# Rank-table matmuls and their DVE evacuation moved behind the first expert block's gate/up product, with TensorE filler matmuls in the routing phase

A Trainium2 kernel in raw Bass, reviewed for correctness before it was run.

## The reference

~~~python
import jax, jax.numpy as jnp
from jax import lax
import numpy as np
D_MODEL = 1024
BATCH = 1
SEQ = 256
DEPTH = 1
DEC_BATCH = 1
DEC_SEQ = 512
PAST_LEN = 128
GRID_W = 64
N_MEM = 256
ATT_HEADS = 8
ATT_KV_HEADS = 2
HEAD_DIM = 64
ATT_WIDTH = ATT_HEADS * HEAD_DIM
KV_WIDTH = ATT_KV_HEADS * HEAD_DIM
Q_BLOCK = 128
ROPE_THETA = 10000.0
ROPE_AXIS_DIM = HEAD_DIM // 2
CONV_WIDTH = D_MODEL - ATT_WIDTH
CONV_KSIZE = 31
MIX_WIDTH = ATT_WIDTH + CONV_WIDTH
IN_WIDTH = ATT_WIDTH + 2 * KV_WIDTH + 2 * CONV_WIDTH
MEM_HEADS = 4
MEM_HEAD_DIM = D_MODEL // MEM_HEADS
N_GROUPS = 4
EXPERTS_PER_GROUP = 8
N_EXPERTS = N_GROUPS * EXPERTS_PER_GROUP
TOP_K = 2
D_EXPERT = 256
LN_EPS = 1e-5
RMS_EPS = 1e-6
DEEPNORM_ALPHA = (2.0 * DEPTH) ** 0.25
DEEPNORM_BETA = (8.0 * DEPTH) ** -0.25
kernel_name = 'hybrid_bidir_encoder_gqa_conformer_hmoe'
def _layer_norm(x, g, b):
    xf = x.astype(jnp.float32)
    mu = jnp.mean(xf, -1, keepdims=True)
    var = jnp.mean(jnp.square(xf - mu), -1, keepdims=True)
    return ((xf - mu) * lax.rsqrt(var + LN_EPS) * g + b).astype(x.dtype)
def _rms_norm(x, g):
    xf = x.astype(jnp.float32)
    return (xf * lax.rsqrt(jnp.mean(xf * xf, -1, keepdims=True) + RMS_EPS) * g).astype(x.dtype)
def _axial_rope_tables(n_tok):
    rows = n_tok // GRID_W
    row = jnp.repeat(jnp.arange(rows, dtype=jnp.float32), GRID_W)
    col = jnp.tile(jnp.arange(GRID_W, dtype=jnp.float32), rows)
    inv_freq = ROPE_THETA ** (-jnp.arange(0, ROPE_AXIS_DIM, 2, dtype=jnp.float32) / ROPE_AXIS_DIM)
    ang = jnp.concatenate([row[:, None] * inv_freq, col[:, None] * inv_freq], -1)
    return jnp.cos(ang), jnp.sin(ang)
def _apply_rope(x, cos, sin):
    xf = x.astype(jnp.float32).reshape(x.shape[:-1] + (HEAD_DIM // 2, 2))
    x0, x1 = xf[..., 0], xf[..., 1]
    c, s = cos[None, :, None, :], sin[None, :, None, :]
    out = jnp.stack([x0 * c - x1 * s, x0 * s + x1 * c], -1)
    return out.reshape(x.shape).astype(x.dtype)
def _blocked_gqa(q, k, v):
    b, s = q.shape[:2]
    rep = ATT_HEADS // ATT_KV_HEADS
    nblk = s // Q_BLOCK
    qb = q.reshape(b, nblk, Q_BLOCK, ATT_KV_HEADS, rep, HEAD_DIM).transpose(1, 0, 2, 3, 4, 5)
    scale = HEAD_DIM ** -0.5
    def one_block(q_blk):
        sc = jnp.einsum('bqhgd,bkhd->bhgqk', q_blk, k, preferred_element_type=jnp.float32) * scale
        p = jax.nn.softmax(sc, axis=-1).astype(v.dtype)
        return jnp.einsum('bhgqk,bkhd->bqhgd', p, v)
    out = lax.map(one_block, qb)
    return out.transpose(1, 0, 2, 3, 4, 5).reshape(b, s, ATT_WIDTH)
def _depthwise_conv(u, w, bias):
    pad = CONV_KSIZE // 2
    out = lax.conv_general_dilated(u, w[:, None, :], window_strides=(1,), padding=[(pad, pad)],
                                   dimension_numbers=('NWC', 'WIO', 'NWC'), feature_group_count=CONV_WIDTH)
    return out + bias
def _parallel_mixer(h, cos, sin, w_in, q_g, k_g, conv_w, conv_b, cln_g, cln_b, w_out):
    b, s, _ = h.shape
    z = h @ w_in
    i1 = ATT_WIDTH
    i2 = i1 + KV_WIDTH
    i3 = i2 + KV_WIDTH
    i4 = i3 + CONV_WIDTH
    q, k, v, a, gate = jnp.split(z, [i1, i2, i3, i4], axis=-1)
    q = _apply_rope(_rms_norm(q.reshape(b, s, ATT_HEADS, HEAD_DIM), q_g), cos, sin)
    k = _apply_rope(_rms_norm(k.reshape(b, s, ATT_KV_HEADS, HEAD_DIM), k_g), cos, sin)
    v = v.reshape(b, s, ATT_KV_HEADS, HEAD_DIM)
    att = _blocked_gqa(q, k, v)
    u = a * jax.nn.sigmoid(gate)
    u = jax.nn.silu(_layer_norm(_depthwise_conv(u, conv_w, conv_b), cln_g, cln_b))
    return jnp.concatenate([att, u], -1) @ w_out
def _memory_xattn(h, mem, w_q, w_k, w_v, w_o):
    b, s, _ = h.shape
    m = mem.shape[1]
    q = (h @ w_q).reshape(b, s, MEM_HEADS, MEM_HEAD_DIM)
    k = (mem @ w_k).reshape(b, m, MEM_HEADS, MEM_HEAD_DIM)
    v = (mem @ w_v).reshape(b, m, MEM_HEADS, MEM_HEAD_DIM)
    sc = jnp.einsum('bqhd,bkhd->bhqk', q, k, preferred_element_type=jnp.float32) * (MEM_HEAD_DIM ** -0.5)
    p = jax.nn.softmax(sc, axis=-1).astype(v.dtype)
    o = jnp.einsum('bhqk,bkhd->bqhd', p, v).reshape(b, s, D_MODEL)
    return o @ w_o
def _hier_moe(h, w_rg, b_rg, w_re, b_re, w_gate, w_up, w_down):
    b, s, d = h.shape
    t = h.reshape(b * s, d)
    g_logits = (t @ w_rg).astype(jnp.float32) + b_rg
    g_prob = jax.nn.softmax(g_logits, axis=-1)
    grp_1h = jax.nn.one_hot(jnp.argmax(g_logits, -1), N_GROUPS, dtype=jnp.float32)
    p_grp = jnp.sum(g_prob * grp_1h, -1, keepdims=True)
    e_logits = jnp.einsum('td,gde->tge', t, w_re).astype(jnp.float32) + b_re
    e_logits = jnp.einsum('tg,tge->te', grp_1h, e_logits)
    top_v, top_i = lax.top_k(e_logits, TOP_K)
    top_w = jax.nn.softmax(top_v, axis=-1) * p_grp
    within = jnp.sum(jax.nn.one_hot(top_i, EXPERTS_PER_GROUP, dtype=jnp.float32) * top_w[..., None], 1)
    comb = (grp_1h[:, :, None] * within[:, None, :]).reshape(-1, N_EXPERTS).astype(t.dtype)
    y = jnp.zeros_like(t)
    for e in range(N_EXPERTS):
        he = jax.nn.silu(t @ w_gate[e]) * (t @ w_up[e])
        y = y + comb[:, e:e + 1] * (he @ w_down[e])
    return y.reshape(b, s, d)
def _encoder(x, mem, ln_in_g, ln_in_b, ln_mem_g, ln_mem_b, w_in, q_norm_g, k_norm_g, conv_w, conv_b,
             conv_ln_g, conv_ln_b, w_mix_out, ln1_g, ln1_b, w_cq, w_ck, w_cv, w_co, ln2_g, ln2_b,
             w_router_g, b_router_g, w_router_e, b_router_e, w_e_gate, w_e_up, w_e_down, ln3_g, ln3_b):
    cos, sin = _axial_rope_tables(x.shape[1])
    h = _layer_norm(x, ln_in_g, ln_in_b)
    m = _layer_norm(mem, ln_mem_g, ln_mem_b)
    for l in range(DEPTH):
        mix = _parallel_mixer(h, cos, sin, w_in[l], q_norm_g[l], k_norm_g[l], conv_w[l], conv_b[l],
                              conv_ln_g[l], conv_ln_b[l], w_mix_out[l])
        h = _layer_norm(DEEPNORM_ALPHA * h + mix, ln1_g[l], ln1_b[l])
        xa = _memory_xattn(h, m, w_cq[l], w_ck[l], w_cv[l], w_co[l])
        h = _layer_norm(DEEPNORM_ALPHA * h + xa, ln2_g[l], ln2_b[l])
        ff = _hier_moe(h, w_router_g[l], b_router_g[l], w_router_e[l], b_router_e[l],
                       w_e_gate[l], w_e_up[l], w_e_down[l])
        h = _layer_norm(DEEPNORM_ALPHA * h + ff, ln3_g[l], ln3_b[l])
    return h
def setup_inputs(seed: int = 0) -> dict:
    key = jax.random.key(seed)
    ks = iter(jax.random.split(key, 40))
    f32 = jnp.float32
    def nrm(shape, scale):
        return jax.random.normal(next(ks), shape, f32) * scale
    def gain(shape):
        return 1.0 + nrm(shape, 0.02)
    d = D_MODEL
    col_scale = jnp.concatenate([
        jnp.ones((ATT_WIDTH + KV_WIDTH,), f32),
        jnp.full((KV_WIDTH + 2 * CONV_WIDTH,), DEEPNORM_BETA, f32)])
    return {
        'x_prompt': nrm((BATCH, SEQ, d), 1.0),
        'x_sample': nrm((DEC_BATCH, DEC_SEQ, d), 1.0),
        'mem_prompt': nrm((BATCH, N_MEM, d), 1.0),
        'mem_sample': nrm((DEC_BATCH, N_MEM, d), 1.0),
        'ln_in_g': gain((d,)),
        'ln_in_b': nrm((d,), 0.02),
        'ln_mem_g': gain((d,)),
        'ln_mem_b': nrm((d,), 0.02),
        'w_in': nrm((DEPTH, d, IN_WIDTH), d ** -0.5) * col_scale,
        'q_norm_g': gain((DEPTH, HEAD_DIM)),
        'k_norm_g': gain((DEPTH, HEAD_DIM)),
        'conv_w': nrm((DEPTH, CONV_KSIZE, CONV_WIDTH), CONV_KSIZE ** -0.5),
        'conv_b': nrm((DEPTH, CONV_WIDTH), 0.02),
        'conv_ln_g': gain((DEPTH, CONV_WIDTH)),
        'conv_ln_b': nrm((DEPTH, CONV_WIDTH), 0.02),
        'w_mix_out': nrm((DEPTH, MIX_WIDTH, d), MIX_WIDTH ** -0.5 * DEEPNORM_BETA),
        'ln1_g': gain((DEPTH, d)),
        'ln1_b': nrm((DEPTH, d), 0.02),
        'w_cq': nrm((DEPTH, d, d), d ** -0.5),
        'w_ck': nrm((DEPTH, d, d), d ** -0.5),
        'w_cv': nrm((DEPTH, d, d), d ** -0.5 * DEEPNORM_BETA),
        'w_co': nrm((DEPTH, d, d), d ** -0.5 * DEEPNORM_BETA),
        'ln2_g': gain((DEPTH, d)),
        'ln2_b': nrm((DEPTH, d), 0.02),
        'w_router_g': nrm((DEPTH, d, N_GROUPS), d ** -0.5),
        'b_router_g': nrm((DEPTH, N_GROUPS), 0.01),
        'w_router_e': nrm((DEPTH, N_GROUPS, d, EXPERTS_PER_GROUP), d ** -0.5),
        'b_router_e': nrm((DEPTH, N_GROUPS, EXPERTS_PER_GROUP), 0.01),
        'w_e_gate': nrm((DEPTH, N_EXPERTS, d, D_EXPERT), d ** -0.5),
        'w_e_up': nrm((DEPTH, N_EXPERTS, d, D_EXPERT), d ** -0.5 * DEEPNORM_BETA),
        'w_e_down': nrm((DEPTH, N_EXPERTS, D_EXPERT, d), D_EXPERT ** -0.5 * DEEPNORM_BETA),
        'ln3_g': gain((DEPTH, d)),
        'ln3_b': nrm((DEPTH, d), 0.02),
    }
def reference(x_prompt, x_sample, mem_prompt, mem_sample, ln_in_g, ln_in_b, ln_mem_g, ln_mem_b, w_in,
              q_norm_g, k_norm_g, conv_w, conv_b, conv_ln_g, conv_ln_b, w_mix_out, ln1_g, ln1_b,
              w_cq, w_ck, w_cv, w_co, ln2_g, ln2_b, w_router_g, b_router_g, w_router_e, b_router_e,
              w_e_gate, w_e_up, w_e_down, ln3_g, ln3_b):
    y_prompt = _encoder(x_prompt, mem_prompt, ln_in_g, ln_in_b, ln_mem_g, ln_mem_b, w_in, q_norm_g, k_norm_g,
                        conv_w, conv_b, conv_ln_g, conv_ln_b, w_mix_out, ln1_g, ln1_b, w_cq, w_ck, w_cv, w_co,
                        ln2_g, ln2_b, w_router_g, b_router_g, w_router_e, b_router_e, w_e_gate, w_e_up,
                        w_e_down, ln3_g, ln3_b)
    y_sample = _encoder(x_sample, mem_sample, ln_in_g, ln_in_b, ln_mem_g, ln_mem_b, w_in, q_norm_g, k_norm_g,
                        conv_w, conv_b, conv_ln_g, conv_ln_b, w_mix_out, ln1_g, ln1_b, w_cq, w_ck, w_cv, w_co,
                        ln2_g, ln2_b, w_router_g, b_router_g, w_router_e, b_router_e, w_e_gate, w_e_up,
                        w_e_down, ln3_g, ln3_b)
    return (y_prompt, y_sample)
_drawn_inputs = setup_inputs
def setup_inputs(seed=0):
    import zlib
    import numpy as np
    out = dict(_drawn_inputs(seed))
    spreads = {}
    factors = {'ln_mem_g': 8.0,
     'ln_mem_b': 7.531,
     'q_norm_g': 8.0,
     'k_norm_g': 8.0,
     'conv_b': 3.79,
     'conv_ln_g': 7.765,
     'conv_ln_b': 8.0,
     'ln1_b': 2.706,
     'ln2_b': 2.683,
     'b_router_g': 33.434,
     'b_router_e': 32.056,
     'ln3_g': 8.387,
     'ln3_b': 7.935}
    for name, (base, spread) in spreads.items():
        noise = np.random.default_rng([zlib.crc32(name.encode()), seed]).standard_normal(out[name].shape)
        drawn = base * np.exp(spread * noise) if base else spread * noise
        out[name] = __import__('jax').numpy.asarray(drawn.astype(out[name].dtype))
    for name, factor in factors.items():
        out[name] = (out[name] * factor).astype(out[name].dtype)
    return out
~~~

## The kernel before

This version passed the check below.

Parts that the change does not touch are left out, as marked.

~~~python
from contextlib import ExitStack
import concourse.bass as bass
from concourse import mybir
F32 = mybir.dt.float32
BF16 = mybir.dt.bfloat16
I32 = mybir.dt.int32
U32 = mybir.dt.uint32
ALU = mybir.AluOpType
ACT = mybir.ActivationFunctionType
AX = mybir.AxisListType
P = 128
D = 1024
KC = D // P
SEQS = ((0, 256), (256, 512))
T = sum(n for _, n in SEQS)
NT = T // P
TILES = [(s, i) for s, (t0, n) in enumerate(SEQS) for i in range(t0 // P, (t0 + n) // P)]
HEADS, KV_HEADS, HD = 8, 2, 64
PAIRS = HEADS // KV_HEADS
NQK = HEADS + KV_HEADS
CONV, TAPS = 512, 31
PAD = TAPS // 2
CC = CONV // P
UW = T + 4 * PAD
AW = UW - 2 * PAD
CONV_AT = tuple(t0 + 2 * PAD * s for s, (t0, n) in enumerate(SEQS))
N_MEM = 256
MT = len(SEQS) * N_MEM // P
MHEADS, MHD = 4, 256
GROUPS, EPG = 4, 8
NE = GROUPS * EPG
FE = 256
NR = GROUPS + NE
LN_EPS, RMS_EPS = 1e-5, 1e-6
ALPHA = 2.0 ** 0.25
C = P
BLOCKS = T // C
FIXED = 6
RANK_CAP = (256,) * 2 + (128,) * 6 + (64,) * 24
MIX = "BPMPMPMPBPMPMPMPP"
GU_SLOTS, D_SLOTS = 6, 4
LIST = 16
BIG = 4095
ABSENT = 4096
SLOT = KC * 512
# ... lines 46 to 69 left out
SELF, CROSS = self_units(), cross_units()
QKV_ORDER = [("q", 0), ("q", 1), ("kv", 0), ("kv", 1)] + [(what, i) for i in range(2, NT) for what in ("q", "kv")]
S_AHEAD = 3
STEPS = len(SELF) // 2
GQ = 2 * P
QKT_AT = {3: (2, 3), 6: (4, 5)}
CK_AT = {0: (0, 1), 1: (2, 3)} | {k: (n + 4,) for n, k in enumerate((2, 3, 4, 5, 6, 7, 8, 10, 11, 13, 14, 15))}
MIX_AT = {18 + n: n for n in range(8)}
MEAN_AT, VAR_AT = 9, 12
SILU_AT = {VAR_AT + 3: (0, 1), VAR_AT + 4: (2, 3)}
TERMS = ("P1", "P2", "P6", "P7", "P4", "P5", "P3")
CQ_CHUNKS = KC // 2
CO_PAIRS = 2
MIX_TERMS = [(a, term) for a in range(2) for term in TERMS[:2]] + [(a, term) for a in range(2) for term in TERMS[2:]]
WARM = 24
CO_WEIGHTS_AT = {10: 0, 12: 1, 14: 2, 16: 3}
TH = T // 2
# ... lines 87 to 101 left out
EXPERT_BLOCKS, RANK_AT = expert_blocks()
NSB = len(EXPERT_BLOCKS)
# ... lines 104 to 106 left out
LAST_BLOCK = {n: max(j for j in range(NSB) if n in experts_of(j)) for n in range(NE)}
# ... lines 108 to 200 left out
def encoder(nc, x, mem, w_slabs, lnp, ln_cols, rope_cos, rope_sin, q_gain, k_gain, cpar_dram, w_router, b_router,
# ... lines 202 to 204 left out
    h2_dram = nc.dram_tensor("h2_rows", [T, D], F32).ap()
    pair_dram = nc.dram_tensor("pair_rows", [2 * T, D], F32).ap()
    table_dram = nc.dram_tensor("slot_table", [T * NE, 2], I32).ap()
    with ExitStack() as ctx:
        def sb(name, shape, dt=F32):
            return ctx.enter_context(nc.sbuf_tensor(name, shape, dt))
        def sem(name):
            return ctx.enter_context(nc.semaphore(name))
        ps = ctx.enter_context(nc.psum_tensor("ps", [P, 8, 512], F32))
# ... lines 214 to 285 left out
        PTP = [hT[:, 2048 * n:2048 * (n + 1)].rearrange("p (h k t) -> p h k t", h=2, k=4) for n in range(2)]
        sprob = [hT[:, 4096 + 512 * n:4096 + 512 * (n + 1)] for n in range(4)]
        PT = [early[:, 2048 * n:2048 * (n + 1)].rearrange("p (k t) -> p k t", k=4) for n in range(2)]
        prob = [memx[:, 512 * n:512 * (n + 1)] for n in range(4)]
# ... lines 290 to 293 left out
        wd = [scr[:, 4096:6144], ringf[:, 4096:6144], ringf[:, 6144:8192], cat[:, 4096:6144]]
        xg = [hT[:, D * n:D * (n + 1)] for n in range(2)]
        xT = [hT[:, D * (2 + n):D * (3 + n)].rearrange("p (k t) -> p k t", k=KC) for n in range(2)]
        yo = [hT[:, D * (4 + n):D * (5 + n)] for n in range(2)]
        act_g = [memx[:, 256 * n:256 * (n + 1)] for n in range(2)]
        hid = [memx[:, 512 + 256 * n:512 + 256 * (n + 1)] for n in range(2)]
        hidT = [memx[:, 1024 + 256 * n:1024 + 256 * (n + 1)].rearrange("p (k t) -> p k t", k=2) for n in range(2)]
        prow = [(cat if n % 2 == 0 else scr)[:, D * (n // 2):D * (n // 2 + 1)] for n in range(2 * NT)]
        hot = [[hT[:, 4096 + 384 * n:4096 + 384 * (n + 1)].bitcast(BF16).rearrange("p (t r) -> p t r", t=NT)
                for n in (2 * m, 2 * m + 1)] for m in range(2)]
        ident = sb("ident", [P, P])
        ones = sb("ones", [P, P])
        ones_c = sb("ones_c", [P, P])
        before = sb("before", [P, P])
# ... lines 308 to 359 left out
        held = [rv(NT * 3 * NE // 2).bitcast(BF16).rearrange("p (t a e) -> p t a e", t=NT, a=3) for _ in range(2)]
        rankf = [rv(NT), rv(NT)]
        keyr, beats, at_rank, atcap = rv(NE), rv(NE), rv(NE), rv(NE)
        capB = rv(P)
# ... lines 364 to 368 left out
        capr = rv(NE, of="late")
        slotf, belowf = rv(NT, of="late"), rv(NT, of="late")
        cnt, keyc, rnk, capc, excess, blocksc, base = (rv(1, of="late") for _ in range(7))
        more = rv(BLOCKS, of="late")
# ... lines 373 to 402 left out
        tabs_ready = sem("tabs_ready")
        conv_sq, conv_norm, conv_out = sem("conv_sq"), sem("conv_norm"), sem("conv_out")
        part_added, chan_sum, sq_halved, sq_sum = sem("part_added"), sem("chan_sum"), sem("sq_halved"), sem("sq_sum")
        max_ready, inv_ready, prob_ready = sem("max_ready"), sem("inv_ready"), sem("prob_ready")
        h2_stored, route_exp, route_const, route_dve = sem("h2_stored"), sem("route_exp"), sem("route_const"), sem("route_dve")
        table_init, slots_ready, table_done, tab_in = sem("table_init"), sem("slots_ready"), sem("table_done"), sem("tab_in")
        counts_in, ctl_ready = sem("counts_in"), sem("ctl_ready")
        wgu_in = [sem(f"wgu_in{n}") for n in range(GU_SLOTS)]
        wd_in = [sem(f"wd_in{n}") for n in range(D_SLOTS)]
        rows_in = [sem(f"rows_in{n}") for n in range(2)]
        rows_out = [sem(f"rows_out{n}") for n in range(2)]
        gidx_ready, sidx_ready, index_seen = sem("gidx_ready"), sem("sidx_ready"), sem("index_seen")
        rowsT_full, rowsT_a, rowsT_d = sem("rowsT_full"), sem("rowsT_a"), sem("rowsT_d")
        gu_full, silu_done, hid_ready, down_full, yo_a, yo_d = (
            sem(n) for n in ("gu_full", "silu_done", "hid_ready", "down_full", "yo_a", "yo_d"))
        hidT_full, hidT_done = sem("hidT_full"), sem("hidT_done")
        order_ready, ranked, scratch_done = sem("order_ready"), sem("ranked"), sem("scratch_done")
        low_ready = sem("low_ready")
        hot_ready, tabs_done = sem("hot_ready"), sem("tabs_done")
        prow_in = [sem(f"prow_in{n}") for n in range(2 * NT)]
        summed = sem("summed")
        prow_used, y_out, scaled = sem("prow_used"), sem("y_out"), sem("scaled")
        block = ctx.enter_context(nc.Block())
        def full(eng, key):
            b, n = place[key]
            eng.wait_ge(bank_full[b], n + 1)
            return ps[:, b, :]
        def was_read(eng, key):
            b, n = place[key]
            eng.wait_ge(bank_free[b], n + 1)
        def later(n):
            return not isinstance(n, int) or n >= 1
        def free(key):
            return bank_free[place[key][0]]
        slab_last = {"a": ("a", CC - 1, 1), "g": ("g", CC - 1, 1), "q": ("q", NT - 1), "kv": ("kv", NT - 1)}
        for j in range(2):
            slab_last |= {f"mix{j}": (("mx", 0, "P5"), ("mx", 1, "P3"))[j], f"ck{j}": ("ck", 4 * j + 3), f"cv{j}": ("cv", "P4", MT // 2 - 1),
# ... lines 440 to 446 left out
        LN_X = list(range(NT))
        LN_M = [LN_X[-1] + 1 + i for i in range(MT)]
# ... lines 449 to 451 left out
        SHORT = (LN_2[-1], LN_3[-1])
        FOLD = LN_X + LN_M
# ... lines 454 to 460 left out
        def _(sp):
# ... lines 462 to 485 left out
            for n in range(2):
                sp.dma_start(chunks(ring[:, n, :])[:, :, 0:P],
                             chunks(w_slabs[n][1], True)[:, :, 0:P]).then_inc(first_in, 16)
            for i in range(2, NT):
                sp.dma_start(hres[:, i, :], x[i * P:(i + 1) * P, :]).then_inc(x_in[i], 16)
# ... lines 491 to 493 left out
            for n in range(2):
                sp.dma_start(chunks(ring[:, n, :])[:, :, P:512],
                             chunks(w_slabs[n][1], True)[:, :, P:512]).then_inc(slab_in[n], 16)
            for i in range(2):
                sp.dma_start(mrow[i], mem[i * P:(i + 1) * P, :]).then_inc(mem_in[i], 16)
# ... lines 499 to 547 left out
            load_gu(4, 4)
            sp.wait_ge(scratch_done, 1)
            load_gu(5, 5)
            sp.wait_ge(order_ready, 1)
# ... lines 552 to 587 left out
        def gb_wait(eng, n):
            if n in LN_1:
                eng.wait_ge(gb1_in, 32)
            else:
                eng.wait_ge(gb_in, 32 * (1 + [n in ns for ns in (LN_2, LN_3)].index(True)))
        def pool_coef(pool, n, link):
            pool.wait_ge(ln_stats, n + 1)
# ... lines 595 to 639 left out
        def _(pool):
# ... lines 641 to 646 left out
            link(g.memset(mhalf[:, :], -0.5))
            g.memset(ones[:, :], 1.0).then_inc(const_pool, 1)
            g.memset(ident[:, :], 0.0).then_inc(const_pool, 1)
            g.memset(ones_c[:, :], 1.0 / CONV).then_inc(const_pool, 1)
            g.memset(epsv[:, :], LN_EPS).then_inc(const_pool, 1)
            pool.wait_ge(const_pool, 4)
            g.affine_select(out=ident[:, :], in_=ident[:, :], compare_op=ALU.not_equal, fill=1.0, base=0,
                            pattern=[[-1, P]], channel_multiplier=1).then_inc(const_pool, 1)
            g.affine_select(out=before[:, :], in_=ones[:, :], compare_op=ALU.is_gt, fill=0.0, base=0,
                            pattern=[[1, P]], channel_multiplier=-1).then_inc(const_pool, 1)
            pool.wait_ge(const_pool, 6)
            g.tensor_copy(ones_h[:, :], ones[:, :]).then_inc(route_const, 1)
            g.tensor_copy(before_h[:, :], before[:, :]).then_inc(route_const, 1)
            g.memset(upad, 0.0).then_inc(const_ready, 1)
# ... lines 661 to 667 left out
            def residual_rows(tiles):
                pool.wait_ge(xgb_in, 32)
                for i in tiles:
                    full(pool, ("hT", 0, i, 0))
                    full(pool, ("hT", 0, i, 1))
                    link(g.tensor_tensor(hres[:, i, :], hres[:, i, :], xgb[:, 0, :], ALU.mult))
                    g.tensor_tensor(hres[:, i, :], hres[:, i, :], xgb[:, 1, :], ALU.add).then_inc(resid_done, 1)
# ... lines 675 to 687 left out
            for tabx, gi in ((qtab, 0), (ktab, 1)):
# ... lines 689 to 691 left out
                link(g.tensor_scalar(tabx[:, 1, :, 0:HD:2], tabx[:, 1, :, 0:HD:2], -1.0, None, ALU.mult))
            pool.sem_inc(tabs_ready, 1)
            norms(LN_M[2:MT])
            def factors(i):
# ... lines 696 to 726 left out
            for a, st in ((desc, (-1, EPG, EPG)), (eiota, (1, NE, 0)), (thr, (C, BLOCKS, 0)),
                          (bcol, (NE, BLOCKS, -BLOCKS * NE)), (riota[1], (1, P, 0)), (riota[2], (1, P, P)),
                          (krow, (-1, NE, NE - 1))):
                g.iota(a, pattern=[[st[0], st[1]]], base=st[2], channel_multiplier=0,
                       allow_small_or_imprecise_dtypes=True).then_inc(route_const, 1)
            g.iota(riotaD.rearrange("p (h r) -> p h r", h=2), pattern=[[0, 2], [1, P // 2]], base=0, channel_multiplier=0,
                   allow_small_or_imprecise_dtypes=True).then_inc(route_const, 1)
            g.iota(jb, pattern=[[-1, BLOCKS], [1, LIST]], base=0, channel_multiplier=0,
                   allow_small_or_imprecise_dtypes=True).then_inc(route_const, 1)
            g.iota(ecol, pattern=[[0, 1]], base=0, channel_multiplier=1,
                   allow_small_or_imprecise_dtypes=True).then_inc(route_const, 1)
            g.iota(kcol, pattern=[[0, 1]], base=NE - 1, channel_multiplier=-1,
                   allow_small_or_imprecise_dtypes=True).then_inc(route_const, 1)
            for a, row1 in ((tilef[0], 0), (tilef[1], T)):
                g.iota(a, pattern=[[P, NT], [row1, 2]], base=-ABSENT, channel_multiplier=0,
                       allow_small_or_imprecise_dtypes=True).then_inc(route_const, 1)
            for r0, r1 in ((0, 2), (2, 8), (8, NE)):
                g.memset(caprank[:, r0:r1], float(RANK_CAP[r0])).then_inc(route_const, 1)
# ... lines 745 to 750 left out
            def row_index(j, k, dst, signal):
# ... lines 752 to 759 left out
                pool.wait_ge(signal, j + 1)
                pool.sem_inc(index_seen, 1)
            def expert(n):
                if n < FIXED:
# ... lines 764 to 777 left out
            def scatter(j):
                if j >= 2:
                    pool.wait_ge(rows_out[j % 2], 16 * (j // 2))
                row_index(j, 1, sidx[j % 2], sidx_ready)
                pool.wait_ge(yo_a, j + 1)
                pool.wait_ge(yo_d, j + 1)
                rows_from(j % 2)
            def col(c):
                return tab[:, bass.ds(2 * c, 1)], tab[:, bass.ds(2 * c + 1, 1)]
            pool.wait_ge(route_dve, 5)
            for k in range(2):
                g.tensor_scalar(held[k][:, :, 0, :], pick[k].rearrange("p t g e -> p t (g e)"), ecol, None,
                                ALU.mult).then_inc(low_ready, 1)
            pool.wait_ge(h2_stored, 16 * NT)
            pool.wait_ge(tabs_done, 1)
            full(pool, ("co", NT - 1, 1))
            gather(0)
            gather(1)
            pool.wait_ge(tabs_done, 3)
            pool.wait_ge(order_ready, 1)
            for m in range(NSB):
                if m + 2 < NSB:
                    gather(m + 2)
                if m >= 1:
                    scatter(m - 1)
            scatter(NSB - 1)
            pool.wait_ge(ctl_ready, 1)
            for b in range(2):
                pool.wait_ge(rows_out[b], 16 * (NSB // 2))
            n_over = pool.value_load(ctl[0:1, 0:1], min_val=0, max_val=LIST)
            with pool.If(n_over > 0):
                pool.wait_ge(table_init, 16)
                for k in range(2):
                    pool.wait_ge(slots_ready, k + 1)
                    for i in range(NT):
                        g.indirect_dma_start(table_dram, bass.IndirectOffsetOnAxis(ap=slots[:, k, i:i + 1], axis=0),
                                             tvals[:, i, k, :], None, bounds_check=T * NE - 1,
# ... lines 815 to 819 left out
                with pool.Fori(0, LIST // 2) as i:
                    with pool.If(2 * i < n_over):
                        cs = [pool.value_load(ctl[0:1, bass.ds(1 + LIST + 2 * i + b, 1)], min_val=0,
                                              max_val=BLOCKS * NE) for b in range(2)]
                        for b in range(2):
                            pool.wait_ge(rowsT_full, NSB + 2 * i)
                            g.tensor_copy(gidx[b][:, :], col(cs[b])[0]).then_inc(gidx_ready, 1)
                            pool.wait_ge(gidx_ready, NSB + 2 * i + b + 1)
                            pool.sem_inc(index_seen, 1)
                            rows_to(b)
                        for b in range(2):
# ... lines 831 to 833 left out
                            pool.wait_ge(yo_d, NSB + 2 * i + b + 1)
                            pool.sem_inc(index_seen, 1)
                            rows_from(b)
                        for b in range(2):
                            pool.wait_ge(rows_out[b], 16 * (NSB // 2 + 1 + i))
            pool.sem_inc(prow_used, 1)
            norms(LN_3)
        @block.scalar
        def _(act):
# ... lines 843 to 849 left out
            def rows_T(layer, i):
                for j in range(2):
                    key = ("hT", layer, i, j)
                    bank = full(act, key)
                    dst = (catv if layer == 2 else hTv)[:, 4 * j:4 * j + 4, i * P:(i + 1) * P]
                    a.activation(dst, bank.rearrange("p (k t) -> p k t", k=4), ACT.Copy).then_inc(free(key), 1)
            def first_T(i):
                key = ("hT", 0, i, 0)
                bank = full(act, key)
                act.wait_ge(lncol_in, 16)
# ... lines 860 to 927 left out
            def exps(kind, units, u0):
# ... lines 929 to 937 left out
                for u, (n, s, h, i, width) in enumerate(units):
# ... lines 939 to 945 left out
                    key = (kind + "S", u)
                    a.activation(prob[u % 4][:, 0:width], ps[:, place[key][0], 0:width], ACT.Exp,
                                 bias=nmax[:, u % 4:u % 4 + 1],
                                 accum_out=rsum[:, u % 4:u % 4 + 1]).then_inc(free(key), 1)
# ... lines 950 to 1058 left out
            def block_act(j, b):
                act.wait_ge(gu_full, j + 1)
                if not isinstance(j, int) or j >= 2:
                    act.wait_ge(hid_ready, j - 1)
                a.activation(act_g[b], ps[:, b, 0:FE], ACT.Silu).then_inc(silu_done, 1)
            def block_act_out(j, b, uses):
                act.wait_ge(down_full, j + 1)
                if later(uses):
                    act.wait_ge(rows_out[b], 16 * uses)
                a.activation(yo[b][:, 0:512], ps[:, 2, :], ACT.Copy).then_inc(yo_a, 1)
            block_act_T(0, 0)
            for m in range(NSB):
# ... lines 1071 to 1087 left out
        def _(dve):
# ... lines 1089 to 1142 left out
            def rotate(i):
# ... lines 1144 to 1148 left out
                A, B = rtmp
# ... lines 1150 to 1196 left out
            def softmax(kind, units, u0):
# ... lines 1198 to 1209 left out
                for u, (n, s, h, i, width) in enumerate(units):
# ... lines 1211 to 1213 left out
                    v.tensor_reduce(nmax[:, u % 4:u % 4 + 1], bank[:, 0:width], AX.X, ALU.max,
                                    negate=True).then_inc(max_ready, 1)
                    if u >= 1:
                        inverse(u - 1)
# ... lines 1218 to 1224 left out
            def pair_max(k):
# ... lines 1226 to 1231 left out
                v.tensor_reduce(nmax[:, c:c + 2], ps[:, b:b + 2, 0:width], AX.X, ALU.max,
                                negate=True).then_inc(max_ready, 1)
            def pair_inverse(k):
                c = 2 * (k % 2)
# ... lines 1236 to 1568 left out
            was_read(dve, "rank")
            def spread(m):
                for k in range(2):
                    if m > 1:
                        full(dve, "firstD")
                    v.tensor_tensor(hot[m % 2][k], along(riota[m], P), over(rankf[k], P), ALU.is_equal).then_inc(hot_ready, 1)
            def tabled(m):
                first = full(dve, ("firstD", "firstA", "firstB")[m])
                def table(n, p0, p1):
                    return v.scalar_tensor_tensor(
                        out=tabs[p0:p1, n, :].rearrange("p (a e) -> p a e", a=2),
                        in0=first[p0:p1, NE:3 * NE].rearrange("p (a e) -> p a e", a=2), scalar=float(ABSENT),
                        in1=low[p0:p1].rearrange("p (a e) -> p a e", a=1).to_broadcast([p1 - p0, 2, NE]),
                        op0=ALU.add, op1=ALU.add)
                link(v.tensor_copy(low, first[:, 0:NE]))
                if m == 0:
                    table(0, 0, 64)
                    table(1, 64, P).then_inc(tabs_done, 1)
                    return
                table(1 + m, 0, P).then_inc(tabs_done, 1)
            for k in range(2):
                link(v.tensor_tensor(rkp, ranks, pk[k], ALU.mult))
                link(v.tensor_reduce(rankf[k], rkp, AX.X, ALU.add))
            spread(0)
            bank = full(dve, "count")
            link(v.tensor_copy(cnt[0:NE], bank[0:NE, 0:1]))
            link(v.scalar_tensor_tensor(out=keyc[0:NE], in0=cnt[0:NE], scalar=float(NE), in1=kcol[0:NE],
                                        op0=ALU.mult, op1=ALU.add))
            bank = full(dve, "counts")
            link(v.scalar_tensor_tensor(out=keyr[0:NE], in0=bank[0:NE, 0:NE], scalar=float(NE), in1=krow[0:NE],
                                        op0=ALU.mult, op1=ALU.add))
            tabled(0)
            link(v.tensor_scalar(beats[0:NE], keyr[0:NE], keyc[0:NE], None, ALU.is_gt))
            link(v.tensor_reduce(rnk[0:NE], beats[0:NE], AX.X, ALU.add))
            v.tensor_scalar(at_rank[0:NE], eiota[0:NE], rnk[0:NE], None, ALU.is_equal).then_inc(ranked, 1)
            dve.wait_ge(ranked, 1)
            link(v.tensor_tensor(atcap[0:NE], at_rank[0:NE], caprank[0:NE], ALU.mult))
            link(v.tensor_reduce(capc[0:NE], atcap[0:NE], AX.X, ALU.add))
            v.tensor_scalar(capB[0:NE], ones[0:NE], capc[0:NE], None, ALU.mult).then_inc(ranked, 1)
            spread(1)
            bank = full(dve, "order")
            v.tensor_copy(ctl[:, 1 + 2 * LIST:1 + 2 * LIST + NE], bank[0:1, 0:NE]).then_inc(order_ready, 1)
            bank = full(dve, "caps")
            v.tensor_copy(capr, bank[:, 0:NE])
            tabled(1)
            spread(2)
            tabled(2)
            v.tensor_copy(belowf, rankf[0]).then_inc(scratch_done, 1)
            def late_slots():
                dve.wait_ge(scratch_done, 1)
                link(v.tensor_tensor(ranks, ranks, along(capr, NE), ALU.subtract))
                link(v.scalar_tensor_tensor(out=ranks, in0=ranks, scalar=float(NE), in1=along(eiota, NE),
                                            op0=ALU.mult, op1=ALU.add))
                for k in range(2):
                    link(v.tensor_tensor(rkp, ranks, pk[k], ALU.mult))
                    link(v.tensor_reduce(slotf, rkp, AX.X, ALU.add))
                    link(v.tensor_scalar(belowf, slotf, 0.0, 1.0e5, ALU.is_lt, ALU.mult))
                    link(v.tensor_tensor(slotf, slotf, belowf, ALU.add))
                    v.tensor_copy(slots[:, k, :], slotf).then_inc(slots_ready, 1)
                    dve.wait_ge(slots_ready, k + 1)
                link(v.tensor_tensor(excess[0:NE], cnt[0:NE], capc[0:NE], ALU.subtract))
                link(v.tensor_scalar(more[0:NE], thr[0:NE], excess[0:NE], None, ALU.is_lt))
                v.tensor_reduce(blocksc[0:NE], more[0:NE], AX.X, ALU.add).then_inc(counts_in, 1)
            def late_weights():
                dve.wait_ge(route_exp, 2)
                link(v.tensor_reduce(gsum, gex, AX.X, ALU.add))
# ... lines 1635 to 1662 left out
            def block_dve_T(j, b):
                dve.wait_ge(rowsT_full, j + 1)
                v.tensor_copy(xT[b][:, 4:8, :], ps[:, 5, :].rearrange("p (k t) -> p k t", k=4)).then_inc(rowsT_d, 1)
            def block_dve_hT(j, b):
                dve.wait_ge(hidT_full, j + 1)
                v.tensor_copy(hidT[b], ps[:, 6, 0:2 * P].rearrange("p (k t) -> p k t", k=2)).then_inc(hidT_done, 1)
            def block_dve(j, b):
                dve.wait_ge(silu_done, j + 1)
                v.tensor_tensor(hid[b], act_g[b], ps[:, b, FE:2 * FE], ALU.mult).then_inc(hid_ready, 1)
            def block_dve_out(j, b, uses):
                dve.wait_ge(down_full, j + 1)
                if later(uses):
                    dve.wait_ge(rows_out[b], 16 * uses)
                v.tensor_copy(yo[b][:, 512:1024], ps[:, 3, :]).then_inc(yo_d, 1)
            block_dve_T(0, 0)
            for m in range(NSB):
                if m >= 1:
                    block_dve_hT(m - 1, (m - 1) % 2)
                block_dve(m, m % 2)
                if m + 1 < NSB:
                    block_dve_T(m + 1, (m + 1) % 2)
                if m >= 1:
                    block_dve_out(m - 1, (m - 1) % 2, (m - 1) // 2)
                if m == 0:
                    late_slots()
                elif m == 1:
                    late_weights()
                elif m == 2:
                    late_list()
            block_dve_hT(NSB - 1, (NSB - 1) % 2)
            block_dve_out(NSB - 1, (NSB - 1) % 2, (NSB - 1) // 2)
            dve.wait_ge(ctl_ready, 1)
            n_over = dve.value_load(ctl[0:1, 0:1], min_val=0, max_val=LIST)
            with dve.Fori(0, LIST // 2) as i:
                with dve.If(2 * i < n_over):
                    for b in range(2):
                        block_dve_T(NSB + 2 * i + b, b)
                        block_dve(NSB + 2 * i + b, b)
# ... lines 1701 to 1721 left out
        def _(pe):
            t = nc.tensor
            def claim(key):
                b, n = place[key]
                if n:
                    pe.wait_ge(bank_free[b], n)
                return ps[:, b, :]
            def done(key, last):
                last.then_inc(bank_full[place[key][0]], 1)
            def slab(name):
                w = w_slabs[slab_names.index(name)][1].shape[1]
# ... lines 1733 to 1738 left out
            def rows_T(layer, i, rows, n):
# ... lines 1740 to 1743 left out
                for j in range(2):
                    key = ("mT", i, j) if layer == "m" else ("hT", layer, i, j)
                    bank = claim(key)
                    for c in range(4):
# ... lines 1748 to 1750 left out
            def gates(c, s):
                t0, length = SEQS[s]
                for name, w in (("a", wa), ("g", wg)):
                    last = product((name, c, s), lambda k: k[:, 0:length], lambda k: w[:, k, c * P:(c + 1) * P],
                                   lambda k: hTv[:, k, t0:t0 + length])
                    done((name, c, s), last)
            def warm(times):
                for _ in range(times):
                    t.matmul(ps[:, 0, 0:P], ones[:, :], ones[:, :], start=True, stop=True)
            pe.wait_ge(const_pool, 1)
            warm(WARM)
# ... lines 1762 to 1765 left out
            for j in range(2):
                was_read(pe, ("hT", 0, 1, j))
            wa, wg = (ring[:, n, :].rearrange("p (k c) -> p k c", k=KC) for n in range(2))
            pe.wait_ge(first_in, 32)
# ... lines 1770 to 1772 left out
            for j in range(2):
                was_read(pe, ("hT", 0, NT - 1, j))
            gates(0, 1)
            wa, wg = slab("a"), slab("g")
# ... lines 1777 to 1995 left out
            for j in range(2):
                was_read(pe, ("hT", 1, MT - 2, j))
            slab_wait(pe, "cq0")
            def cq_term(term, w, rows):
# ... lines 2000 to 2025 left out
            def route(i):
                for j in range(2):
                    was_read(pe, ("hT", 2, i, j))
                for k in range(KC):
                    last = t.matmul(logits[:, i * NR:(i + 1) * NR], catv[:, k, i * P:(i + 1) * P], wr[:, k, :],
# ... lines 2031 to 2056 left out
                co_term(a, "P5", coS["S1"], coT["T1"])
                pe.wait_ge(co_combined, 8 + 6 * a)
                co_term(a, "P3", coS["S4"], coB[1][1])
            h2_T(1)
            for i in range(2 * CO_PAIRS, NT):
                for j in range(2):
                    last = product(("co", i, j), lambda k: k, lambda k: hTv[:, k, i * P:(i + 1) * P],
                                   lambda k: wo[j][:, k, :])
                    done(("co", i, j), last)
                    if j == 0:
                        route(i - 4)
                h2_T(i - 2)
            route(2)
            h2_T(NT - 2)
            route(3)
            route(4)
            h2_T(NT - 1)
            done("route", route(NT - 1))
            pe.wait_ge(route_dve, 4)
            bank = claim("rank")
            t.matmul(bank[:, 0:NT * NE], before_h[:, :], both.rearrange("p t e -> p (t e)"), start=True, stop=False)
            for i in range(NT - 1):
                m = NT - 1 - i
                last = t.matmul(bank[:, (i + 1) * NE:NT * NE].rearrange("p (t e) -> p t e", t=m), ones_h[:, :],
                                both[:, i:i + 1, :].to_broadcast([P, m, NE]), start=False, stop=(m == 1))
            done("rank", last)
            def first(m):
                key = ("firstD", "firstA", "firstB")[m]
                bank = claim(key)
                if m == 0:
                    pe.wait_ge(low_ready, 2)
                for k in range(2):
                    pe.wait_ge(hot_ready, 2 * m + k + 1)
                    for i in range(NT):
                        last = t.matmul(bank[:, 0:3 * NE], hot[m % 2][k][:, i, :],
                                        held[k][:, i, :, :].rearrange("p a e -> p (a e)"),
                                        start=(k == 0 and i == 0), stop=(k == 1 and i == NT - 1))
                done(key, last)
            bank = claim("count")
            for i in range(NT):
                last = t.matmul(bank[0:NE, 0:1], both[:, i, :], ones_h[:, 0:1], start=(i == 0), stop=(i == NT - 1))
            done("count", last)
            bank = claim("counts")
            for i in range(NT):
                last = t.matmul(bank[0:NE, 0:NE], ones_h[:, 0:NE], both[:, i, :], start=(i == 0), stop=(i == NT - 1))
            done("counts", last)
            first(0)
            pe.wait_ge(ranked, 1)
            bank = claim("order")
            last = t.matmul(bank[0:1, 0:NE], ecol[0:NE], at_rank[0:NE], start=True, stop=True)
            done("order", last)
            pe.wait_ge(ranked, 2)
            bank = claim("caps")
            last = t.matmul(bank[:, 0:NE], capB[0:NE], ident[0:NE, 0:NE], start=True, stop=True)
            done("caps", last)
            first(1)
            first(2)
            def late_base():
                pe.wait_ge(counts_in, 1)
                last = t.matmul(ps[0:NE, 7, 0:1], before[0:NE, 0:NE], blocksc[0:NE], start=True, stop=True)
                done("base", last)
            def late_list():
                pe.wait_ge(counts_in, 2)
                w = BLOCKS * LIST
                hits = hitm[0:NE].rearrange("p b j -> p (b j)")
                t.matmul(ps[0:1, 7, 0:w], ecol[0:NE], hits, start=True, stop=True)
                last = t.matmul(ps[0:1, 7, w:2 * w], ones[0:NE, 0:1], hits, start=True, stop=True)
                done("list", last)
            def block_T(j, b, uses):
                pe.wait_ge(rows_in[b], 16 * (uses + 1))
                if not isinstance(j, int) or j >= 1:
                    pe.wait_ge(rowsT_a, j)
                    pe.wait_ge(rowsT_d, j)
                for c in range(KC):
                    last = t.transpose(ps[:, 4 + c // 4, c % 4 * P:(c % 4 + 1) * P], xg[b][:, c:D:KC],
                                       ident[:, :])
                last.then_inc(rowsT_full, 1)
            def gu_out(h0, h1, b):
                return ps[h0:h1, b, :].rearrange("p (m f) -> p m f", m=2)
            def gu_of(slot, k):
                return wgu[slot].rearrange("p (m k f) -> p m k f", m=2, k=KC)[:, :, k, :]
# ... lines 2138 to 2154 left out
            def block_hT(j, b):
# ... lines 2156 to 2158 left out
                for k in range(2):
                    last = t.transpose(ps[:, 6, k * P:(k + 1) * P], hid[b][:, k:FE:2], ident[:, :])
                last.then_inc(hidT_full, 1)
            def block_down(j):
                b = j % 2
                pe.wait_ge(hidT_done, j + 1)
                for n in experts_of(j):
                    pe.wait_ge(wd_in[n % D_SLOTS], 16 * (n // D_SLOTS + 1))
                if j >= 1:
                    pe.wait_ge(yo_a, j)
                    pe.wait_ge(yo_d, j)
                pair = EXPERT_BLOCKS[j][0] == "pair"
                for n in range(2):
                    for k in range(2):
                        for h, x in enumerate(experts_of(j)):
                            w = wd[x % D_SLOTS].rearrange("p (k f) -> p k f", k=2)
                            h0, h1 = (64 * h, 64 * h + 64) if pair else (0, P)
                            last = t.matmul(ps[h0:h1, 2 + n, :], hidT[b][:, k, h0:h1], w[:, k, n * 512:(n + 1) * 512],
                                            start=(k == 0), stop=(k == 1))
                last.then_inc(down_full, 1)
            block_T(0, 0, 0)
            for m in range(NSB):
                block_gu(m)
                if m >= 1:
                    block_hT(m - 1, (m - 1) % 2)
                if m + 1 < NSB:
                    block_T(m + 1, (m + 1) % 2, (m + 1) // 2)
                if m >= 1:
                    block_down(m - 1)
                if m == 1:
                    late_base()
                elif m == 2:
                    late_list()
            block_hT(NSB - 1, (NSB - 1) % 2)
            block_down(NSB - 1)
            pe.wait_ge(ctl_ready, 1)
            n_over = pe.value_load(ctl[0:1, 0:1], min_val=0, max_val=LIST)
            with pe.Fori(0, LIST // 2) as i:
                with pe.If(2 * i < n_over):
                    for b in range(2):
                        j = NSB + 2 * i + b
                        block_T(j, b, NSB // 2 + i)
# ... lines 2201 to 2213 left out
                        for n in range(2):
                            for k in range(2):
                                last = t.matmul(ps[:, 2 + n, :], hidT[b][:, k, :], w[:, k, n * 512:(n + 1) * 512],
                                                start=(k == 0), stop=(k == 1))
                        last.then_inc(down_full, 1)
# ... lines 2219 to 2226 left out
def kernel(**inputs):
# ... lines 2228 to 2250 left out
    d = {k: nc.dram_tensor(k, v.shape, mybir.dt.from_np(v.dtype), kind="ExternalInput").ap() for k, v in arrays.items()}
    y = nc.dram_tensor("y", (T, D), F32, kind="ExternalOutput").ap()
# ... lines 2253 to 2260 left out
~~~

## The change

The change gets the first expert block started sooner. The two later rank tables (`firstA`, `firstB`) are computed after `block_gu(0)` and evacuated after `block_dve(0, 0)`, since the first gathers need only the `firstD` table. A new semaphore `two_gathered` holds the DVE's `spread(1)` and `spread(2)` until Pool has issued `gather(0)` and `gather(1)`. Dependency-free `filler` matmuls keep TensorE clocked up while it waits on the routing arithmetic.

~~~diff
--- before.py
+++ after.py
@@ -417,9 +417,9 @@
             sem(n) for n in ("gu_full", "silu_done", "hid_ready", "down_full", "yo_a", "yo_d"))
         hidT_full, hidT_done = sem("hidT_full"), sem("hidT_done")
         order_ready, ranked, scratch_done = sem("order_ready"), sem("ranked"), sem("scratch_done")
         low_ready = sem("low_ready")
-        hot_ready, tabs_done = sem("hot_ready"), sem("tabs_done")
+        hot_ready, tabs_done, two_gathered = sem("hot_ready"), sem("tabs_done"), sem("two_gathered")
         prow_in = [sem(f"prow_in{n}") for n in range(2 * NT)]
         summed = sem("summed")
         prow_used, y_out, scaled = sem("prow_used"), sem("y_out"), sem("scaled")
         block = ctx.enter_context(nc.Block())
@@ -792,8 +792,9 @@
             pool.wait_ge(tabs_done, 1)
             full(pool, ("co", NT - 1, 1))
             gather(0)
             gather(1)
+            pool.sem_inc(two_gathered, 1)
             pool.wait_ge(tabs_done, 3)
             pool.wait_ge(order_ready, 1)
             for m in range(NSB):
                 if m + 2 < NSB:
@@ -1604,17 +1605,15 @@
             dve.wait_ge(ranked, 1)
             link(v.tensor_tensor(atcap[0:NE], at_rank[0:NE], caprank[0:NE], ALU.mult))
             link(v.tensor_reduce(capc[0:NE], atcap[0:NE], AX.X, ALU.add))
             v.tensor_scalar(capB[0:NE], ones[0:NE], capc[0:NE], None, ALU.mult).then_inc(ranked, 1)
-            spread(1)
             bank = full(dve, "order")
             v.tensor_copy(ctl[:, 1 + 2 * LIST:1 + 2 * LIST + NE], bank[0:1, 0:NE]).then_inc(order_ready, 1)
             bank = full(dve, "caps")
             v.tensor_copy(capr, bank[:, 0:NE])
-            tabled(1)
+            dve.wait_ge(two_gathered, 1)
+            spread(1)
             spread(2)
-            tabled(2)
-            v.tensor_copy(belowf, rankf[0]).then_inc(scratch_done, 1)
             def late_slots():
                 dve.wait_ge(scratch_done, 1)
                 link(v.tensor_tensor(ranks, ranks, along(capr, NE), ALU.subtract))
                 link(v.scalar_tensor_tensor(out=ranks, in0=ranks, scalar=float(NE), in1=along(eiota, NE),
@@ -1678,8 +1677,12 @@
             for m in range(NSB):
                 if m >= 1:
                     block_dve_hT(m - 1, (m - 1) % 2)
                 block_dve(m, m % 2)
+                if m == 0:
+                    tabled(1)
+                    tabled(2)
+                    v.tensor_copy(belowf, rankf[0]).then_inc(scratch_done, 1)
                 if m + 1 < NSB:
                     block_dve_T(m + 1, (m + 1) % 2)
                 if m >= 1:
                     block_dve_out(m - 1, (m - 1) % 2, (m - 1) // 2)
@@ -2071,8 +2074,13 @@
             route(3)
             route(4)
             h2_T(NT - 1)
             done("route", route(NT - 1))
+            def filler(times):
+                b = place[("hT", 2, NT - 1, 1)][0]
+                for _ in range(times):
+                    t.matmul(ps[:, b, 0:P], ones[:, :], ones[:, :], start=True, stop=True)
+            filler(26)
             pe.wait_ge(route_dve, 4)
             bank = claim("rank")
             t.matmul(bank[:, 0:NT * NE], before_h[:, :], both.rearrange("p t e -> p (t e)"), start=True, stop=False)
             for i in range(NT - 1):
@@ -2099,19 +2107,20 @@
             bank = claim("counts")
             for i in range(NT):
                 last = t.matmul(bank[0:NE, 0:NE], ones_h[:, 0:NE], both[:, i, :], start=(i == 0), stop=(i == NT - 1))
             done("counts", last)
+            filler(12)
             first(0)
+            filler(5)
             pe.wait_ge(ranked, 1)
             bank = claim("order")
             last = t.matmul(bank[0:1, 0:NE], ecol[0:NE], at_rank[0:NE], start=True, stop=True)
             done("order", last)
             pe.wait_ge(ranked, 2)
             bank = claim("caps")
             last = t.matmul(bank[:, 0:NE], capB[0:NE], ident[0:NE, 0:NE], start=True, stop=True)
             done("caps", last)
-            first(1)
-            first(2)
+            filler(12)
             def late_base():
                 pe.wait_ge(counts_in, 1)
                 last = t.matmul(ps[0:NE, 7, 0:1], before[0:NE, 0:NE], blocksc[0:NE], start=True, stop=True)
                 done("base", last)
@@ -2178,8 +2187,11 @@
                 last.then_inc(down_full, 1)
             block_T(0, 0, 0)
             for m in range(NSB):
                 block_gu(m)
+                if m == 0:
+                    first(1)
+                    first(2)
                 if m >= 1:
                     block_hT(m - 1, (m - 1) % 2)
                 if m + 1 < NSB:
                     block_T(m + 1, (m + 1) % 2, (m + 1) // 2)
~~~

## The check

The check is the build for the chip, then a run in the instruction-level simulator with its race detector on. The run must end, and the outputs must be finite and agree with the reference within bounds. The ways it can end:

A. it passes
B. a data race: two accesses to the same memory (SBUF, PSUM or DRAM) that nothing orders, a PSUM bank conflict among them
C. a semaphore race: a wait that different increments can meet, or an increment or clear that is not ordered with a wait and can change what the wait sees
D. deadlock or hang: instructions wait on each other for ever, whether the build finds the cycle, the simulator stops, or the run times out
E. NaN or inf turns up in an output or on the way
F. wrong values: finite, but they differ from the reference by more than the check allows
G. a read of memory that was never written or still holds another tile's data, or an access out of bounds
H. the build refuses the kernel: no space, an operand or instruction that the hardware rules do not allow, or a check of the builder such as low-precision accumulation
I. the chip stops the program with an error

## The review, before the run

**Waits and cycles.** DVE stops at `dve.wait_ge(two_gathered, 1)`. Pool raises it after `gather(0)` and `gather(1)`, which need `tabs_done` 1, and `tabled(0)` comes earlier in DVE order. PE then runs `block_T(0)`, `block_gu(0)`, `first(1)` and `first(2)`. The two table products need `hot_ready` 3–4 and 5–6, which both spreads raise before `block_dve_T(0, 0)`.

DVE's `tabled(1)` and `tabled(2)` then bring `tabs_done` to 3. That releases Pool for `gather(2)`, which PE first needs at `block_T(2)` in trip m=1. `scratch_done` still has one increment. It gates `load_gu(5,5)`, and a pair block 0 needs only weight slots 0 and 1. No cycle appears.

**hot buffers.** `hot` occupies `hT[4096:5632]`, clear of `xg` (0:2048) and `xT` (2048:4096), but it overlaps `yo`. The first `yo` write waits for `down_full` 1, and `block_down(0)` follows `first(2)` in PE order. `spread(2)` rewrites `hot[0]` only after `full(dve, "firstD")`. Safe.

**Scratch lifetime.** `held`, `low` and `rankf` now live through block 0. `scratch_done` still follows `tabled(2)`, so the slot-5 load stays ordered. `late_slots` still waits for it, which also covers `capr`. The scratch must not share `memx[0:1536]` with `act_g`, `hid` and `hidT`. The gate on slot 5 alone suggests it does not.

**low.** `table(2, 0, P)` reads `low`, and `tabled(2)` then rewrites it with only a `firstB` wait between. Before, `first(2)` needed `spread(2)`, which followed `tabled(1)`, so a semaphore chain covered this. Now only DVE order does. It is write-after-read on one in-order engine. The Trainium skill's VectorE page says the next op starts only once the pipe empties. The documented hazard there is read-after-write, which `link` covers.

**Filler bank.** `filler` writes the bank of `("hT", 2, NT - 1, 1)` without a claim. `route(NT-1)` has already run `was_read` on it, so the old reader is finished. Later use is the question. `count`, `counts`, `firstD`, `order`, `caps`, `firstA` and `firstB` show no increment of `bank_free`, so they must sit in seven different banks for `claim` to pass. The filler is harmless if its bank belongs to `firstA` or `firstB`, whose writes now follow every filler, or to no later key. A rotating allocator would give that.

**Block banks: least trust.** The old order made PE wait for `hot_ready` 6 before `block_T(0)`. That also ordered it after DVE's reads of `order` and `caps`. Now `block_T(0)` writes banks 4 and 5 after only `rows_in[0]`, which carries `tabs_done` 1. `count`, `counts` and `firstD` are covered by that; `order` and `caps` are not.

So `order` and `caps` must lie outside banks 4 and 5. `firstA` must avoid 0, 4 and 5, and `firstB` must avoid 0, where `block_gu(0)` is still being read. The old version already kept `firstB` out of 4 and 5. Banks 1, 2, 3, 6 and 7 are safe for the tables: `block_gu(1)` needs `xT[1]`, whose DVE half comes after `tabled(2)`. The bank plan is not in view, so this stays open. Naming the filler bank through `place` suggests the plan was consulted.

**Other points.** The fillers use the same fp32 `ones` operands and shape as `warm`. Every real group begins with `start=True`, so leftover filler data cannot accumulate. `two_gathered` has one increment and one waiter. Routing arithmetic and numerics are unchanged.

Chances: A 0.51, B 0.37, C 0.01, D 0.04, E 0.01, F 0.03, G 0.02, H 0.01, I 0.00.

Forecast: A

## The result

The version failed with a data race.

~~~text
RaceCondition: Single-core race (core 0)
WRITE(ring) without proper synchronization with prior op READ(ring) which is DVE instruction #677, but this WRITE is only synchronized with DVE instructions through #676.
Prior Instruction I-5244 : DVE TensorScalarPtr wait:S[dve_step]>=77 out=[dt.uint32@tabs_set+128:[[256, 128], [1, 64]]] in=[dt.float32@ps_set+3616:[[4096, 128], [1, 64]], 4096, dt.float32@ring_set+9864:[[12288, 128], [0, 2], [1, 32]]] op0=AluOpType.add reverse0=False op1=AluOpType.add reverse1=False apply_transpose=False is_tensor_scalar_addr=False is_scalar_tensor_tensor=True is_tensor_tensor_scan=False negate_second_output=False  update:S[tabs_done]++1
Current Instruction I-5246 : DVE TensorCopy wait:S[bank_full6]>=25 out=[dt.float32@ring_set+9864:[[12288, 128], [1, 32]]] in=[dt.float32@ps_set+3072:[[4096, 128], [1, 32]]]  update:S[dve_step]++1
~~~

## The repair

A later version passed the same check. Against the failing version:

~~~diff
--- before.py
+++ after.py
@@ -1575,18 +1575,20 @@
                     v.tensor_tensor(hot[m % 2][k], along(riota[m], P), over(rankf[k], P), ALU.is_equal).then_inc(hot_ready, 1)
             def tabled(m):
                 first = full(dve, ("firstD", "firstA", "firstB")[m])
                 def table(n, p0, p1):
                     return v.scalar_tensor_tensor(
                         out=tabs[p0:p1, n, :].rearrange("p (a e) -> p a e", a=2),
                         in0=first[p0:p1, NE:3 * NE].rearrange("p (a e) -> p a e", a=2), scalar=float(ABSENT),
                         in1=low[p0:p1].rearrange("p (a e) -> p a e", a=1).to_broadcast([p1 - p0, 2, NE]),
                         op0=ALU.add, op1=ALU.add)
+                if m:
+                    dve.wait_ge(tabs_done, m)
                 link(v.tensor_copy(low, first[:, 0:NE]))
                 if m == 0:
                     table(0, 0, 64)
                     table(1, 64, P).then_inc(tabs_done, 1)
                     return
                 table(1 + m, 0, P).then_inc(tabs_done, 1)
             for k in range(2):
                 link(v.tensor_tensor(rkp, ranks, pk[k], ALU.mult))
                 link(v.tensor_reduce(rankf[k], rkp, AX.X, ALU.add))
~~~

## Why

The two instructions in the message can be read from their operands. `I-5244` is a `scalar_tensor_tensor` that writes `tabs_set+128` in rows of 256. At 64 elements per table, that is table 2, so the instruction is `table(1 + m, 0, P)` of `tabled(1)`. Its PSUM input starts at 3616 = 7*512 + 32, in bank 7. Its second input is `ring_set+9864`, 32 elements read twice through a step of 0. That is `low` with `to_broadcast([p1 - p0, 2, NE])`.

`I-5246` is a `TensorCopy` of 32 elements from 3072 = 6*512, bank 6, into the same `ring_set+9864`. That is `v.tensor_copy(low, first[:, 0:NE])` of `tabled(2)`.

So `tabled(2)` overwrites `low` while nothing the detector counts shows that `tabled(1)` has finished reading it. The reader updates only `tabs_done`. The writer waits only on `bank_full6>=25`, the `full(dve, ...)` for `firstB`.

That wait used to be enough. The old DVE order was `tabled(1)`, `spread(2)`, `tabled(2)`. On PE, `first(2)` waits for `hot_ready` 2*2 + 1 and 2*2 + 2, which `spread(2)` raises. `spread(2)` came after `table(2, 0, P)`, so a filled `firstB` bank proved the read was over.

The change puts `spread(1)` and `spread(2)` together, ahead of both evacuations. `hot_ready` now reaches 6 before `tabled(1)` starts, so `first(2)` can fill bank 6 without waiting for the read. What remains is what DVE itself had waited for: `dve_step>=77`, on which the reader started. This fits "only synchronized with DVE instructions through #676", where #676 would be `tabled(1)`'s linked copy into `low`. The reader is #677. The body of `link` is not printed, so naming #676 is an inference.

The pair `tabled(0)` / `tabled(1)` is still covered. `tabled(1)` waits for `firstA`, which needs `spread(1)`, and that runs after `tabled(0)`. `dve.wait_ge(two_gathered, 1)` also follows Pool's wait for `tabs_done` 1.

In the repair, `if m:` with `dve.wait_ge(tabs_done, m)` stands directly before the copy into `low`. For m=2 it waits for the second increment of `tabs_done`, which only the reading instruction in `tabled(1)` gives. The write is therefore ordered after completion of the read. This is a real ordering, not a silencing of the check.

It cannot hang, because each value waited for is raised by an earlier DVE instruction. For m=1 the wait is redundant. No other line changed, so the fillers, `two_gathered` and the moved products stayed in the passing version. The PSUM bank assignment they rely on is cleared for the run that was checked.

The evidence does not settle whether the values of `tabs` were ever wrong in the failing version, since the run stopped at the race.

## On a chip

Harm on a chip is not settled. The Trainium skill, "VectorE: DVE Perf Modes", measures stale data for an unwaited same-engine read-after-write, but it gives no measurement for a write after a read. By that page's model the second copy is not a held instruction, since its input and output start in the same quadrants as before and the earlier op has no pointer scalar. It may therefore start before the earlier op ends, though both stream in order, so nothing shown proves that the copy overtakes the read.

## The review in hindsight

The review found the exact pair and the lost chain: "Now only DVE order does." It then closed the suspicion with "It is write-after-read on one in-order engine." That step assumed, without checking, that program order on one engine counts as synchronisation. It also leaned on the next op starting only once the pipe empties. The same skill page says that the gap is not a data-visibility fence and that an op which is not held starts earlier.

The kernel's own code argued against the dismissal. In `late_slots`, `v.tensor_copy(slots[:, k, :], slotf).then_inc(slots_ready, 1)` is followed by `dve.wait_ge(slots_ready, k + 1)`. This holds back the next trip's rewrite of `slotf` until a read on the same engine is done. The reduction that reads `rkp` is also wrapped in `link` before `rkp` is rewritten, though that `link` serves the next read of `slotf` as well. Read beside these, `table(1 + m, 0, P).then_inc(tabs_done, 1)` followed by a fresh write of `low` is missing its wait.

The review gave B 0.37, but its place of least trust was the PSUM bank plan. The passing version, which differs only by the added wait, shows no fault there.

## What to carry to other kernels

When a change reorders phases on one engine, list each scratch buffer that successive phases reuse and find the semaphore value that proves the last read is over. A round trip through another engine may have supplied that proof by accident, and hoisting its producer can remove it. The race detector used here did not accept program order on VectorE as ordering a write after a read, so for each such reuse look for a wait, direct or through another engine, that cannot be met before the reading instruction has finished.
